# A change to a kernel

A Trainium2 kernel in raw Bass. Each change is traced through the code before it is run; then its result is given, and at the end why.

## The inputs

From the reference program:

~~~python
D_MODEL = 1024
BATCH = 1
SEQ = 2048
DEPTH = 1
PLE_DIM = 256
HEAD_DIM = 64
ATTN_HEADS = 8
KV_HEADS = 2
ATTN_WIDTH = ATTN_HEADS * HEAD_DIM
IDX_HEADS = 4
IDX_DIM = 64
TOPK_MAX = 256
Q_BLOCK = 128
POOL_WINDOWS = (2, 4, 8, 16)
POOL_GROUPS = len(POOL_WINDOWS)
POOL_WIDTH = D_MODEL - ATTN_WIDTH
POOL_GROUP_DIM = POOL_WIDTH // POOL_GROUPS
MIX_WIDTH = ATTN_WIDTH + POOL_WIDTH
D_FF = 4 * D_MODEL
ROPE_THETA = 500000.0
ROT_DIM = HEAD_DIM // 4
EPS = 1e-6
ATTN_SCALE = HEAD_DIM ** -0.5
IDX_SCALE = IDX_DIM ** -0.5
IN_WIDTHS = (ATTN_HEADS * HEAD_DIM,
             KV_HEADS * HEAD_DIM,
             KV_HEADS * HEAD_DIM,
             IDX_HEADS * IDX_DIM,
             IDX_DIM,
             IDX_HEADS,
             POOL_WIDTH)
IN_WIDTH = sum(IN_WIDTHS)
IN_SPLITS = tuple(int(v) for v in np.cumsum(IN_WIDTHS)[:-1])
kernel_name = "hybrid_dsa_pool_parallel_block"
_drawn_inputs = setup_inputs
def setup_inputs(seed: int = 0) -> dict:
    key = jax.random.key(seed)
    ks = jax.random.split(key, 20)
    f32 = jnp.float32
    def nrm(k, shape, fan_in):
        return jax.random.normal(k, shape, f32) * (fan_in ** -0.5)
    def gain(k, n):
        return 1.0 + 0.05 * jax.random.normal(k, (DEPTH, n), f32)
    x = jax.random.normal(ks[0], (BATCH, SEQ, D_MODEL), f32)
    p = jax.random.normal(ks[1], (DEPTH, BATCH, SEQ, PLE_DIM), f32)
    offset = jax.random.randint(ks[2], (BATCH, 1), 0, 4096, dtype=jnp.int32)
    positions = (offset + jnp.arange(SEQ, dtype=jnp.int32)[None, :]).astype(jnp.int32)
    return {
        "x": x,
        "p": p,
        "positions": positions,
        "g_mix_pre": gain(ks[3], D_MODEL),
        "w_in": nrm(ks[4], (DEPTH, D_MODEL, IN_WIDTH), D_MODEL),
        "w_pool": nrm(ks[5], (DEPTH, POOL_GROUPS, POOL_GROUP_DIM, POOL_GROUP_DIM), POOL_GROUP_DIM),
        "pool_scale": 1.0 + 0.1 * jax.random.normal(ks[6], (DEPTH, POOL_WIDTH), f32),
        "w_o": nrm(ks[7], (DEPTH, MIX_WIDTH, D_MODEL), MIX_WIDTH),
        "g_mix_post": gain(ks[8], D_MODEL),
        "g_mlp_pre": gain(ks[9], D_MODEL),
        "w_up": nrm(ks[10], (DEPTH, D_MODEL, D_FF), D_MODEL),
        "w_down": nrm(ks[11], (DEPTH, D_FF, D_MODEL), D_FF),
        "g_mlp_post": gain(ks[12], D_MODEL),
        "w_ple_gate": nrm(ks[13], (DEPTH, D_MODEL, D_MODEL), D_MODEL),
        "w_ple_proj": nrm(ks[14], (DEPTH, PLE_DIM, D_MODEL), PLE_DIM),
        "g_ple_post": gain(ks[15], D_MODEL),
    }
def setup_inputs(seed=0):
    import zlib
    import numpy as np
    out = dict(_drawn_inputs(seed))
    spreads = {}
    factors = {}
    for name, (base, spread) in spreads.items():
        noise = np.random.default_rng([zlib.crc32(name.encode()), seed]).standard_normal(out[name].shape)
        drawn = base * np.exp(spread * noise) if base else spread * noise
        out[name] = __import__('jax').numpy.asarray(drawn.astype(out[name].dtype))
    for name, factor in factors.items():
        out[name] = (out[name] * factor).astype(out[name].dtype)
    return out
~~~

## The kernel

This version passes the check below. Parts that the changes do not touch are left out, as marked.

~~~python
from contextlib import ExitStack
import numpy as np
import concourse.bass as bass
from concourse import mybir
P = 128
F32 = mybir.dt.float32
F32R = mybir.dt.float32r
I32 = mybir.dt.int32
ALU = mybir.AluOpType
ACT = mybir.ActivationFunctionType
AX_X = mybir.AxisListType.X
HEAD = 64
Q_HEADS = 8
KV_HEADS = 2
IDX_HEADS = 4
KEEP = 256
WINDOWS = (2, 4, 8, 16)
HALO = 16
ROT_HALF = 8
THETA = 500000.0
EPS = 1e-6
MASKED = -1.0e30
TAKEN = -3.0e38
ROUND = 12582912.0
TWO_PI = (6.28125, 1.9340515136718750e-3, 2 * np.pi - 6.28125 - 1.9340515136718750e-3)
PI_SAFE = 3.1415925
TILES = 16
STEPS = [(0, 1, P, 2 * P)] + [(i, 2, P * (i + 2), P * (i + 3)) for i in range(1, TILES - 1, 2)] + [(TILES - 1, 1, TILES * P, 0)]
def blocks_of(keys):
    tiles = keys // P
    n = -(-tiles // 4)
    cuts = [tiles * b // n * P for b in range(n + 1)]
    return [(lo, hi - lo) for lo, hi in zip(cuts, cuts[1:])]
class Count:
    def __init__(self, per_group):
        self.per = per_group
        self.before = [sum(per_group[g] * STEPS[g][1] for g in range(n)) for n in range(len(STEPS))]
    def at(self, g, t, k):
        return self.before[g] + t * self.per[g] + k
def hybrid_block(nc, x, p, positions, g_mix_pre, w_in, w_pool, pool_scale, w_o, g_mix_post,
                 g_mlp_pre, w_up, w_down, g_mlp_post, w_ple_gate, w_ple_proj, g_ple_post, out):
    S, D = x.shape[1], x.shape[2]
    T = S // P
    K = D // P
    W_IN = w_in.shape[2]
    FF = w_up.shape[2]
    PLE = p.shape[3]
    KP = PLE // P
    G = len(WINDOWS)
    Z_A, Z_B = 512, 1024
    Z_POOL = W_IN - G * P
    Z_C = Z_POOL - Z_B
    CH = 512
    CT = CH // P
    NCH = S // CH
    FT = FF // P
    QUARTERS = 4
    QF = FT // QUARTERS
    PIECES = 2 * FT
    AHEAD = 3
    ZB = Q_HEADS + IDX_HEADS + 2 * (KV_HEADS + 1)
    NQ = Q_HEADS + IDX_HEADS
    assert (S, D, T, K, FT) == (2048, 1024, 16, 8, 32) and Z_C == HEAD + IDX_HEADS
    h2_dram = nc.dram_tensor("h2_scratch", [S, D], F32, kind="Internal").ap()
    hnT_dram = nc.dram_tensor("hnT_scratch", [P, K, S], F32, kind="Internal").ap()
    q_dram = nc.dram_tensor("q_scratch", [S, NQ * HEAD], F32, kind="Internal").ap()
    pool_dram = nc.dram_tensor("pool_scratch", [P, G, S], F32, kind="Internal").ap()
    with ExitStack() as ctx:
        def alloc(stack):
            return lambda name, shape, dt=F32: stack.enter_context(nc.sbuf_tensor(name, shape, dt))
        def sem(name):
            return ctx.enter_context(nc.semaphore(name))
        bank = ctx.enter_context(nc.psum_tensor("bank", [P, 8, 512], F32))
# ... lines 74 to 112 left out
        sbB = alloc(tile_stack)
        wo_sb = sbB("wo_sb", [P, K, D])
        score = sbB("score", [P, S])
        work = sbB("work", [P, S])
        probs = sbB("probs", [P, 2, S])
        relu = sbB("relu", [P, 2, 512])
        probsT = sbB("probsT", [P, 2, 512])
        mask = sbB("mask", [P, S])
        q_t = sbB("q_t", [P, NQ, 2, HEAD])
        q_parts = sbB("q_parts", [P, NQ, P], F32R)
        mixT_t = sbB("mixT_t", [P, K, P])
        o_sb = sbB("o_sb", [P, Q_HEADS, HEAD])
        x_t = sbB("x_t", [P, D])
        h2_t = sbB("h2_t", [P, D])
        hn2_t = sbB("hn2_t", [P, D])
        hn2T_t = sbB("hn2T_t", [P, K, P])
        g_post_row = sbB("g_post_row", [P, D])
        top8 = sbB("top8", [P, 8])
        block_max = sbB("block_max", [P, 2, 4])
        neg_max = sbB("neg_max", [P, Q_HEADS])
        denom = sbB("denom", [P, Q_HEADS])
        inv_denom = sbB("inv_denom", [P, Q_HEADS])
        ssB = sbB("ssB", [P, 4])
        msB = sbB("msB", [P, 2])
# ... lines 137 to 190 left out
        mixer_step = sem("mixer_step")
# ... lines 192 to 201 left out
        qi_hi = sem("qi_hi")
        qi_lo = sem("qi_lo")
        tail_ld = sem("tail_ld")
        idx_ps = sem("idx_ps")
        relu_rdy = sem("relu_rdy")
        score_step = sem("score_step")
        top_step = sem("top_step")
        mask_rdy = sem("mask_rdy")
        s_ps = sem("s_ps")
        masked_s = sem("masked_s")
        negmax_rdy = sem("negmax_rdy")
        exp_rdy = sem("exp_rdy")
        pT_ps = sem("pT_ps")
# ... lines 215 to 256 left out
        out_st = sem("out_st")
        x_tiles = x[0].rearrange("(t p) d -> t p d", p=P)
        out_tiles = out[0].rearrange("(t p) d -> t p d", p=P)
        top_blocks = [len(blocks_of(g[3])) if g[3] > KEEP else 0 for g in STEPS]
        idx_n = Count([IDX_HEADS * n for n in top_blocks])
        score_n = Count([IDX_HEADS * n + 1 if n else 0 for n in top_blocks])
        top_n = Count([2 * KEEP // 8 + 1 if n else 0 for n in top_blocks])
        head_n = Count([Q_HEADS * len(blocks_of(g[2])) for g in STEPS])
        UP = ((0, 1), (4, 5))
        DOWN = (((4, 5, 6, 7), (0, 1, 2, 3)), ((0, 1, 2, 3), (4, 5, 6, 7)))
        HN = 4
        KS = K // HN
        def split4(ap):
            return ap.rearrange("p (a b) -> p a b", b=P)
        def piece_width(p):
            return P if p % (2 * QF) < QF else 512
        def raw_piece(p):
            load = w_raw[:, p // 2 % 2, :]
            if piece_width(p) == P:
                return load.rearrange("p (k f) -> p k f", f=2 * P)[:, :, (p % 2) * P:(p % 2 + 1) * P]
            return load.rearrange("p (a d) -> p a d", d=512)[:, (p % 2) * 2:(p % 2) * 2 + 2, :]
        def over(cols, width):
            return cols.unsqueeze(2).to_broadcast([P, cols.shape[1], width])
        def twice(ap):
            heads = ap.rearrange("p (a d) -> p a d", d=HEAD)
            return heads.unsqueeze(2).to_broadcast([P, heads.shape[1], 2, HEAD])
        block = ctx.enter_context(nc.Block())
        @block.sync
        def _(sp):
            def row_over_partitions(dst, src):
                return sp.dma_start(dst, src.to_broadcast([P, D]))
            sp.dma_start(pos_i[:], positions[0].rearrange("(t p) -> p t", p=P),
# ... lines 289 to 293 left out
            def load_x(i, u):
                sp.dma_start(x_in[:, u, :], x_tiles[i]).then_inc(x_ld[u], 16)
            def hold():
                sp.nop(nofuse=True)
# ... lines 298 to 410 left out
        def _(pool):
            pool.memset(ident[:], 0.0).then_inc(setup_step, 1)
            pool.memset(causal[:], 0.0).then_inc(setup_step, 1)
            pool.memset(zp[:, :, 0:HALO], 0.0).then_inc(setup_step, 1)
            pool.memset(minus_half[:], -0.5).then_inc(setup_step, 1)
            for n in range(ROT_HALF):
                f = np.float32(THETA) ** np.float32(-2.0 * n / (2 * ROT_HALF))
                pool.memset(freq[:, n:n + 1], float(f)).then_inc(setup_step, 1)
            for g, w in enumerate(WINDOWS):
                pool.memset(edge[:, g, :], 1.0).then_inc(setup_step, 1)
            pool.wait_ge(setup_step, 4 + ROT_HALF + G)
            for g, w in enumerate(WINDOWS):
                for t in range(w - 1):
                    pool.memset(edge[:, g, t:t + 1], float(w) / (t + 1)).then_inc(const_rdy, 1)
            pool.affine_select(out=ident[:], in_=ident[:], compare_op=ALU.not_equal, fill=1.0, base=0,
                               pattern=[[-1, P]], channel_multiplier=1).then_inc(const_rdy, 1)
            pool.affine_select(out=causal[:], in_=causal[:], compare_op=ALU.is_ge, fill=MASKED, base=P,
                               pattern=[[-1, 384]], channel_multiplier=1).then_inc(const_rdy, 1)
            pool.wait_ge(const_rdy, sum(WINDOWS) - G + 2)
            def inv_root(i, u):
                pool.wait_ge(ms_rdy, i + 1)
                nc.gpsimd.tensor_tensor(rstd[:, u:u + 1], ms[:, u:u + 1], minus_half[:], ALU.pow).then_inc(rstd_rdy, 1)
            STEPS = 10
            def mixer(i, first):
                pool.wait_ge(zp_ev, i + 1)
                if not first:
                    pool.wait_ge(y_ps, i)
                W = HALO + P
                done = [0]
                def link(ins):
                    done[0] += 1
                    ins.then_inc(mixer_step, 1)
                    pool.wait_ge(mixer_step, i * STEPS + done[0])
                sums = [sum_a, sum_b, sum_a, sum_b]
                src = zp
                for g in range(G):
                    lo, sh = 2 ** (g + 1) - 1, 2 ** g
                    link(nc.gpsimd.tensor_tensor(sums[g][:, g:G, lo:W], src[:, g:G, lo:W],
                                                 src[:, g:G, lo - sh:W - sh], ALU.add))
                    src = sums[g]
                if first:
                    for g in range(G):
                        edged = sums[g][:, g, HALO:2 * HALO]
                        nc.gpsimd.tensor_tensor(edged, edged, edge[:, g, :], ALU.mult).then_inc(edge_step, 1)
                    pool.wait_ge(edge_step, G)
                for g, w in enumerate(WINDOWS):
                    pool.nop(nofuse=True)
                    link(nc.gpsimd.tensor_scalar(r_pool[:, g, :], sums[g][:, g, HALO:W], 1.0 / w, None, ALU.mult))
                link(nc.gpsimd.tensor_tensor(r_pool[:], r_pool[:], zp[:, :, HALO:W], ALU.subtract))
                pool.nop(nofuse=True)
                link(nc.gpsimd.tensor_copy(zp[:, :, 0:HALO], zp[:, :, P:P + HALO]))
# ... lines 462 to 472 left out
            mixer(T - 1, False)
            def tail_roots(i):
                for n in range(2):
                    pool.wait_ge(msB_rdy, 2 * i + n + 1)
                    nc.gpsimd.tensor_tensor(rstdB[:, n:n + 1], msB[:, n:n + 1], minus_half[:],
                                            ALU.pow).then_inc(rstdB_rdy, 1)
            with pool.Fori(0, T) as i:
                tail_roots(i)
            with pool.Fori(0, NCH) as c:
                for n in range(2 * CT):
                    pool.wait_ge(msC_rdy, 2 * CT * c + n + 1)
                    nc.gpsimd.tensor_tensor(rstdC[:, n:n + 1], msC[:, n:n + 1], minus_half[:],
                                            ALU.pow).then_inc(rstdC_rdy, 1)
        @block.scalar
        def _(act):
            act.wait_ge(turns_rdy, 1)
            nc.scalar.activation(trig[:], turns[:], ACT.Sin).then_inc(trig_rdy, 1)
            def evacuate_z(i, u, stored):
# ... lines 491 to 494 left out
                nc.scalar.activation(zb[:, 0:8, :], bank[:, 2, :].rearrange("p (a d) -> p a d", d=HEAD),
                                     ACT.Copy, scale=HEAD ** -0.5).then_inc(za_ev, 1)
                act.wait_ge(zb_ps, i + 1)
                nc.scalar.copy(zb[:, 12:16, :].rearrange("p (a e) d -> p a e d", e=2), twice(bank[:, 3, 0:128])).then_inc(zb_ev, 1)
# ... lines 499 to 504 left out
            def evacuate_pool(i, first):
                act.wait_ge(zp_ps, i + 1)
                if not first:
                    act.wait_ge(mixer_step, 10 * i)
                nc.scalar.copy(zp[:, :, HALO:], split4(bank[:, 5, :])).then_inc(zp_ev, 1)
            def evacuate_k(i):
                act.wait_ge(kT_ps, i + 1)
                nc.scalar.copy(k_hi[:, :, bass.ts(i, P)], split4(bank[:, 6, 0:3 * P])).then_inc(k_hi_ev, 1)
# ... lines 513 to 534 left out
            def split_queries(i, indexer):
                if indexer:
                    act.wait_ge(qiT_ps, i)
                    nc.scalar.copy(q_parts[:, Q_HEADS:, :], split4(bank[:, 2, :])).then_inc(qi_hi, 1)
                act.wait_ge(qT_ps, i + 1)
                for n in range(2):
                    nc.scalar.copy(q_parts[:, 4 * n:4 * n + 4, :], split4(bank[:, 5 + n, :])).then_inc(q_hi, 1)
            def idx_relu(g, t):
                n = 0
                for o, w in blocks_of(STEPS[g][3]):
                    for h in range(IDX_HEADS):
                        act.wait_ge(idx_ps, idx_n.at(g, t, n + 1))
                        if n >= 2:
                            act.wait_ge(score_step, score_n.at(g, t, n - 1))
                        nc.scalar.activation(relu[:, n % 2, 0:w], bank[:, n % 2, 0:w], ACT.Relu).then_inc(relu_rdy, 1)
                        n += 1
            def tail(i):
                act.wait_ge(oT_ps, i + 1)
                nc.scalar.copy(mixT_t[:, 0:4, :], split4(bank[:, 5, :])).then_inc(mixT_rdy, 1)
                for n in range(2):
                    act.wait_ge(wo_ps, i + 1)
                    nc.scalar.activation(hn2_t[:, n * 512:(n + 1) * 512], bank[:, n, :], ACT.Square,
                                         scale=float(D) ** -0.5, accum_out=ssB[:, n:n + 1]).then_inc(ssB_rdy, 1)
                act.wait_ge(h2_step, 3 * i + 3)
                nc.scalar.activation(hn2_t[:], h2_t[:], ACT.Square, scale=float(D) ** -0.5,
                                     accum_out=ssB[:, 2:3]).then_inc(ssB_rdy, 1)
            def attend(g, t, i):
                keys = STEPS[g][2]
                blks = blocks_of(keys)
                nb = len(blks)
                def exp(h):
                    act.wait_ge(negmax_rdy, Q_HEADS * i + h + 1)
                    nc.scalar.activation(probs[:, h % 2, 0:keys], probs[:, h % 2, 0:keys], ACT.Exp,
                                         bias=neg_max[:, h:h + 1], accum_out=denom[:, h:h + 1]).then_inc(exp_rdy, 1)
                exp(0)
                for h in range(Q_HEADS):
                    if h + 1 < Q_HEADS:
                        exp(h + 1)
                    for b, (o, w) in enumerate(blks):
                        m = h * nb + b
                        act.wait_ge(pT_ps, head_n.at(g, t, m + 1))
                        if m >= 2:
                            act.wait_ge(pv_ps, head_n.at(g, t, m - 1))
                        nc.scalar.copy(probsT[:, m % 2, 0:w], bank[:, 5 + m % 2, 0:w]).then_inc(pT_ev, 1)
            def attn_step(g, t, i):
                split_queries(i, top_blocks[g] > 0)
                if top_blocks[g]:
                    idx_relu(g, t)
                if g > 0:
                    tail(i - 1)
                attend(g, t, i)
            for g, (i0, n, _, _) in enumerate(STEPS):
                if g < 2 or n == 1:
                    for t in range(n):
                        attn_step(g, t, i0 + t)
                else:
                    with act.Fori(0, n) as t:
                        attn_step(g, t, i0 + t)
            tail(T - 1)
            def mlp_chunk(c, first):
                def split(p):
                    if p >= PIECES:
                        return
                    act.wait_ge(raw_ld[p // 2 % 2], 16 * (PIECES // 4 * c + p // 4 + 1))
                    if p >= 4 or not first:
                        act.wait_ge(piece_used, PIECES * c + p - 3)
                    nc.scalar.copy(w_hi[:, p % 4, :].rearrange("p (k f) -> p k f", f=piece_width(p)), raw_piece(p)).then_inc(w_hi_rdy, 1)
                split(0)
                act.wait_ge(hn2T_ld, 16 * c + 16)
                for n in range(HN):
                    ks = slice(KS * n, KS * (n + 1))
                    nc.scalar.copy(hn_hi[:, ks, :], hn_lo[:, ks, :].bitcast(F32)).then_inc(hn_hi_rdy, 1)
                for p in range(1, AHEAD):
                    split(p)
                for n in range(2):
                    act.wait_ge(pT2_ps, 2 * c + n + 1)
                    nc.scalar.copy(pT[:, n, :], bank[:, (3, 7)[n], :]).then_inc(pT2_ev, 1)
                for q in range(QUARTERS):
                    for f in range(QF):
                        split(2 * QF * q + f + AHEAD)
                        F = QF * q + f
                        act.wait_ge(piece_used, PIECES * c + 2 * QF * q + f + 1)
                        if F >= 2 or not first:
                            act.wait_ge(hid_step, 2 * (FT * c + F - 1))
                        nc.scalar.activation(square[:, f % 2, :], bank[:, UP[q % 2][f % 2], :], ACT.Relu).then_inc(relu2_step, 1)
                        act.wait_ge(relu2_step, 2 * (FT * c + F) + 1)
                        nc.scalar.activation(square[:, f % 2, :], square[:, f % 2, :], ACT.Square).then_inc(relu2_step, 1)
                    for d in range(QF):
                        split(2 * QF * q + QF + d + AHEAD)
                for a in range(CT):
                    act.wait_ge(down_ev, 2 * CT * QUARTERS * (c + 1) - CT + a + 1)
                    if a > 0:
                        act.wait_ge(ssC_rdy, 3 * CT * c + a)
                    nc.scalar.activation(junk[:], y[:, a, :], ACT.Square, scale=float(D) ** -0.5,
                                         accum_out=ssC[:, a:a + 1]).then_inc(ssC_rdy, 1)
                for a in range(CT):
                    i = CT * c + a
                    act.wait_ge(out_step, 2 * i)
                    for n in range(2):
                        act.wait_ge(gate_ps, 2 * i + n + 1)
                        nc.scalar.activation(sig[:, n * 512:(n + 1) * 512], bank[:, (2, 4)[n], :],
                                             ACT.Sigmoid).then_inc(sig_rdy, 1)
                    for n in range(2):
                        act.wait_ge(ge_rdy, 2 * i + n + 1)
                        nc.scalar.activation(junk[:, n * 512:(n + 1) * 512], sig[:, n * 512:(n + 1) * 512], ACT.Square,
                                             scale=float(D) ** -0.5, accum_out=ssC[:, CT + n:CT + n + 1]).then_inc(ssC_rdy, 1)
                    act.wait_ge(out_step, 2 * i + 2)
                    act.dma_start(out[0, bass.ts(i, P), :], out_t[:]).then_inc(out_st, 16)
# ... lines 643 to 646 left out
        def _(dve):
# ... lines 648 to 650 left out
            def link(ins):
                done[0] += 1
                ins.then_inc(rot_setup, 1)
                dve.wait_ge(rot_setup, done[0])
# ... lines 655 to 669 left out
            def norm(i, u):
                dve.wait_ge(ss_rdy, i + 1)
                nc.vector.tensor_scalar(ms[:, u:u + 1], ss[:, u:u + 1], EPS, None, ALU.add).then_inc(ms_rdy, 1)
                dve.wait_ge(rstd_rdy, i + 1)
                nc.vector.tensor_scalar(xn[:], x_in[:, u, :], rstd[:, u:u + 1], None, ALU.mult).then_inc(xn_rdy, 1)
# ... lines 675 to 684 left out
            def evacuate_y(i):
                dve.wait_ge(y_ps, i + 1)
                dve.wait_ge(pool_st, 16 * i)
                nc.vector.tensor_tensor(y_pool[:], split4(bank[:, 0, :]), over(pool_scale_col[:], P), ALU.mult).then_inc(y_ev, 1)
# ... lines 689 to 719 left out
            def weigh_scores(g, t, i):
                keys = STEPS[g][3]
                n = 0
                for o, w in blocks_of(keys):
                    for h in range(IDX_HEADS):
                        dve.wait_ge(relu_rdy, idx_n.at(g, t, n + 1))
                        dst, wh = score[:, o:o + w], w_idx[:, i, h:h + 1]
                        if h == 0:
                            nc.vector.tensor_scalar(dst, relu[:, n % 2, 0:w], wh, None, ALU.mult).then_inc(score_step, 1)
                        else:
                            dve.wait_ge(score_step, score_n.at(g, t, n))
                            nc.vector.scalar_tensor_tensor(out=dst, in0=relu[:, n % 2, 0:w], scalar=wh, in1=dst,
                                                           op0=ALU.mult, op1=ALU.add).then_inc(score_step, 1)
                        n += 1
                dve.wait_ge(score_step, score_n.at(g, t, n))
                last = score[:, keys - 2 * P:keys]
                nc.vector.tensor_tensor(last, last, causal[:, bass.ds(P - P * t, 2 * P)], ALU.add).then_inc(score_step, 1)
                dve.wait_ge(score_step, score_n.at(g, t, n + 1))
            def take_top(g, t, rounds):
                keys = STEPS[g][3]
                for r in rounds:
                    src = score if r == 0 else work
                    dve.nop(nofuse=True)
                    nc.vector.max(top8[:], src[:, 0:keys]).then_inc(top_step, 1)
                    dve.wait_ge(top_step, top_n.at(g, t, 2 * r + 1))
                    dve.nop(nofuse=True)
                    nc.vector.match_replace(work[:, 0:keys], top8[:], src[:, 0:keys], TAKEN).then_inc(top_step, 1)
                    dve.wait_ge(top_step, top_n.at(g, t, 2 * r + 2))
            def mask_rest(g, t):
                keys = STEPS[g][3]
                nc.vector.tensor_tensor(work[:, 0:keys], work[:, 0:keys], score[:, 0:keys], ALU.is_equal).then_inc(top_step, 1)
                dve.wait_ge(top_step, top_n.at(g, t, KEEP // 4 + 1))
                nc.vector.tensor_scalar(mask[:, 0:keys], work[:, 0:keys], MASKED, None, ALU.mult).then_inc(mask_rdy, 1)
            def residual(i):
                dve.wait_ge(ssB_rdy, 3 * i + 2)
                nc.vector.tensor_scalar(msB[:, 0:1], ssB[:, 0:1], ssB[:, 1:2], EPS, ALU.add, ALU.add).then_inc(msB_rdy, 1)
                dve.wait_ge(rstdB_rdy, 2 * i + 1)
                dve.wait_ge(h2_st, 16 * i)
                for n in range(2):
                    cols = slice(n * 512, (n + 1) * 512)
                    nc.vector.scalar_tensor_tensor(out=h2_t[:, cols], in0=bank[:, n, :], scalar=rstdB[:, 0:1],
                                                   in1=g_post_row[:, cols], op0=ALU.mult, op1=ALU.mult).then_inc(h2_step, 1)
                dve.wait_ge(h2_step, 3 * i + 2)
                dve.wait_ge(tail_ld, 32 * i + 32)
                nc.vector.tensor_tensor(h2_t[:], h2_t[:], x_t[:], ALU.add).then_inc(h2_step, 1)
            def normalise(i):
                dve.wait_ge(ssB_rdy, 3 * i + 3)
                nc.vector.tensor_scalar(msB[:, 1:2], ssB[:, 2:3], EPS, None, ALU.add).then_inc(msB_rdy, 1)
                dve.wait_ge(rstdB_rdy, 2 * i + 2)
                nc.vector.tensor_scalar(hn2_t[:], h2_t[:], rstdB[:, 1:2], None, ALU.mult).then_inc(hn2_rdy, 1)
            def evacuate_hn2T(i):
                dve.wait_ge(hn2T_ps, i + 1)
                dve.wait_ge(hn2T_st, 16 * i)
                for n in range(2):
                    nc.vector.tensor_tensor(hn2T_t[:, 4 * n:4 * n + 4, :], split4(bank[:, 5 + n, :]),
                                            over(g_mlp_col[:, 4 * n:4 * n + 4], P), ALU.mult).then_inc(hn2T_rdy, 1)
            def mask_head(g, t, i, h):
                blks = blocks_of(STEPS[g][2])
                nb = len(blks)
                dve.wait_ge(pT_ps, head_n.at(g, t, max(h - 1, 0) * nb))
                for b, (o, w) in enumerate(blks):
                    m = h * nb + b
                    dve.wait_ge(s_ps, head_n.at(g, t, m + 1))
                    dve.nop(nofuse=True)
                    nc.vector.tensor_tensor_reduce(out=probs[:, h % 2, o:o + w], in0=bank[:, 2 + m % 3, 0:w],
                                                   in1=mask[:, o:o + w], scale=1.0, scalar=TAKEN, op0=ALU.add,
                                                   op1=ALU.max, accum_out=block_max[:, h % 2, b:b + 1]).then_inc(masked_s, 1)
                dve.wait_ge(masked_s, head_n.at(g, t, (h + 1) * nb))
                nc.vector.tensor_reduce(neg_max[:, h:h + 1], block_max[:, h % 2, 0:nb], AX_X, ALU.max,
                                        negate=True).then_inc(negmax_rdy, 1)
            def outputs(g, t, i):
                dve.wait_ge(pv_ps, head_n.at(g, t, head_n.per[g]))
                nc.vector.reciprocal(inv_denom[:], denom[:]).then_inc(invden_rdy, 1)
                dve.wait_ge(invden_rdy, i + 1)
                nc.vector.tensor_tensor(o_sb[:], bank[:, 7, :].rearrange("p (h d) -> p h d", d=HEAD),
                                        over(inv_denom[:], HEAD), ALU.mult).then_inc(o_rdy, 1)
            def split_queries(i, indexer):
                low = slice(P // 2, P)
                if indexer:
                    dve.wait_ge(qi_hi, i)
                    part = q_parts[low, Q_HEADS:, :]
                    nc.vector.tensor_tensor(part, split4(bank[low, 2, :]), part.bitcast(F32), ALU.subtract).then_inc(qi_lo, 1)
                dve.wait_ge(q_hi, 2 * i + 2)
                for n in range(2):
                    part = q_parts[low, 4 * n:4 * n + 4, :]
                    nc.vector.tensor_tensor(part, split4(bank[low, 5 + n, :]), part.bitcast(F32), ALU.subtract).then_inc(q_lo, 1)
            def attn_step(g, t, i):
                picking = top_blocks[g] > 0
                rounds = range(KEEP // 8 if picking else 0)
                split_queries(i, picking)
                if picking:
                    weigh_scores(g, t, i + 1)
                if g > 0:
                    residual(i - 1)
                take_top(g, t, rounds[:2])
                if g > 0:
                    normalise(i - 1)
                take_top(g, t, rounds[2:5])
                if g > 0:
                    evacuate_hn2T(i - 1)
                take_top(g, t, rounds[5:8])
                for h in range(Q_HEADS):
                    mask_head(g, t, i, h)
                    take_top(g, t, rounds[8 + 3 * h:11 + 3 * h])
                if picking:
                    mask_rest(g, t)
                elif STEPS[g][3]:
                    nc.vector.tensor_copy(mask[:, 0:2 * P], causal[:, 0:2 * P]).then_inc(mask_rdy, 1)
                outputs(g, t, i)
            dve.wait_ge(mixer_step, 10 * T)
            dve.wait_ge(const_rdy, sum(WINDOWS) - G + 2)
            dve.wait_ge(q_st[0], 8 * T)
            dve.wait_ge(q_st[1], 8 * T)
            dve.wait_ge(pool_st, 16 * T)
            dve.wait_ge(wo_ld, 16 * (K + 1))
            nc.vector.memset(mask[:], MASKED).then_inc(mask_rdy, 1)
            dve.wait_ge(mask_rdy, 1)
            nc.vector.tensor_copy(mask[:, 0:P], causal[:, P:2 * P]).then_inc(mask_rdy, 1)
            dve.wait_ge(mask_rdy, 2)
            for g, (i0, n, _, _) in enumerate(STEPS):
                if g < 2 or n == 1:
                    for t in range(n):
                        attn_step(g, t, i0 + t)
                        dve.wait_ge(mask_rdy, min(i0 + t + 3, T + 1))
                else:
                    with dve.Fori(0, n) as t:
# ... lines 846 to 852 left out
            def mlp_chunk(c, first):
                def split(p):
                    if p >= PIECES:
                        return
                    dve.wait_ge(w_hi_rdy, PIECES * c + p + 1)
                    out_p, hi_p = (w[:, p % 4, :].rearrange("p (k f) -> p k f", f=piece_width(p)) for w in (w_lo, w_hi))
                    nc.vector.tensor_tensor(out_p, raw_piece(p), hi_p.bitcast(F32), ALU.subtract).then_inc(w_lo_rdy, 1)
# ... lines 860 to 880 left out
                for q in range(QUARTERS):
                    for f in range(QF):
# ... lines 883 to 885 left out
                        F = QF * q + f
# ... lines 887 to 931 left out
        def _(pe):
# ... lines 933 to 992 left out
            def turn_queries(i, indexer):
                if indexer:
                    pe.wait_ge(qi_ld, 32 * i)
                    for h in range(IDX_HEADS):
                        last = nc.tensor.transpose(bank[:, 2, h * P:(h + 1) * P],
                                                   q_t[:, Q_HEADS + h].rearrange("p e d -> p (e d)"), ident[:])
                    last.then_inc(qiT_ps, 1)
                pe.wait_ge(q_ld, 32 * i + 32)
                for h in range(Q_HEADS):
                    last = nc.tensor.transpose(bank[:, 5 + h // 4, (h % 4) * P:(h % 4 + 1) * P],
                                               q_t[:, h].rearrange("p e d -> p (e d)"), ident[:])
                last.then_inc(qT_ps, 1)
            def exact_product(dst, q, key, o, w):
                nc.tensor.matmul(dst, q_parts[:, q, :], k_hi[:, key, o:o + w], start=True, stop=False)
                return nc.tensor.matmul(dst, q_parts[:, q, :], k_lo[:, key, o:o + w], start=False, stop=True)
            def index(g, t, i):
                pe.wait_ge(qi_lo, i)
                n = 0
                for o, w in blocks_of(STEPS[g][3]):
                    for h in range(IDX_HEADS):
                        if n >= 2:
                            pe.wait_ge(relu_rdy, idx_n.at(g, t, n - 1))
                        exact_product(bank[:, n % 2, 0:w], Q_HEADS + h, 2, o, w).then_inc(idx_ps, 1)
                        n += 1
                pe.wait_ge(relu_rdy, idx_n.at(g, t, n))
            def output_projection(i):
                pe.wait_ge(o_rdy, i + 1)
# ... lines 1020 to 1027 left out
            def transpose_hn2(i):
                pe.wait_ge(hn2_rdy, i + 1)
                transposes((5, 6), hn2_t, hn2T_ps)
                pe.wait_ge(hn2T_rdy, 2 * i + 2)
            def attend(g, t, i):
                keys = STEPS[g][2]
                blks = blocks_of(keys)
                nb = len(blks)
                def scores(h):
                    for b, (o, w) in enumerate(blks):
                        m = h * nb + b
                        if m >= 3:
                            pe.wait_ge(masked_s, head_n.at(g, t, m - 2))
                        exact_product(bank[:, 2 + m % 3, 0:w], h, h // (Q_HEADS // KV_HEADS), o, w).then_inc(s_ps, 1)
                def weigh(h, b):
                    o, w = blks[b]
                    m = h * nb + b
                    kv = h // (Q_HEADS // KV_HEADS)
                    pe.wait_ge(pT_ev, head_n.at(g, t, m + 1))
                    for a in range(w // P):
                        kt = o // P + a
                        last = nc.tensor.matmul(bank[:, 7, h * HEAD:(h + 1) * HEAD], probsT[:, m % 2, a * P:(a + 1) * P],
                                                values[:, kt, HEAD * kv:HEAD * (kv + 1)],
                                                start=(kt == 0), stop=(kt == keys // P - 1))
                    last.then_inc(pv_ps, 1)
                scores(0)
                for h in range(Q_HEADS):
                    if h + 1 < Q_HEADS:
                        scores(h + 1)
                    pe.wait_ge(exp_rdy, Q_HEADS * i + h + 1)
                    for b, (o, w) in enumerate(blks):
                        m = h * nb + b
                        if m >= 2:
                            pe.wait_ge(pT_ev, head_n.at(g, t, m - 1))
                        for a in range(w // P):
                            last = nc.tensor.transpose(bank[:, 5 + m % 2, a * P:(a + 1) * P],
                                                       probs[:, h % 2, o + a * P:o + (a + 1) * P], ident[:])
                        last.then_inc(pT_ps, 1)
                        if b > 0:
                            weigh(h, b - 1)
                    weigh(h, nb - 1)
            def attn_step(g, t, i):
                turn_queries(i, top_blocks[g] > 0)
                if top_blocks[g]:
                    index(g, t, i)
                pe.wait_ge(q_lo, 2 * i + 2)
                if g > 0:
                    output_projection(i - 1)
                    transpose_hn2(i - 1)
                attend(g, t, i)
# ... lines 1078 to 1087 left out
            def split_product(dst, lhs, rhs, first, last):
                for n, (a, b) in enumerate(((0, 0), (0, 1), (1, 0))):
                    ins = nc.tensor.matmul(dst, lhs[a], rhs[b], start=(first and n == 0), stop=(last and n == 2))
                return ins
# ... lines 1092 to 1152 left out
_INS = ["x", "p", "positions", "g_mix_pre", "w_in", "w_pool", "pool_scale", "w_o", "g_mix_post",
        "g_mlp_pre", "w_up", "w_down", "g_mlp_post", "w_ple_gate", "w_ple_proj", "g_ple_post"]
def kernel(**inputs):
# ... lines 1156 to 1159 left out
    for name in _INS:
        a = np.ascontiguousarray(inputs[name])
        arrays[f"in_{name}"] = a
        args.append(nc.dram_tensor(f"in_{name}", a.shape, mybir.dt.from_np(a.dtype), kind="ExternalInput").ap())
    shape = arrays["in_x"].shape
    args.append(nc.dram_tensor("out_h", shape, F32, kind="ExternalOutput").ap())
# ... lines 1166 to 1169 left out
~~~

## The check

Each version is built for the chip and then run in the instruction-level simulator with its race detector on. The run must end, and the outputs must be finite and agree with the reference within bounds. A version can fail by a data race, a semaphore race, a deadlock, NaN or inf, wrong values, a read of memory that it has not written, or a refusal by the build. The simulator fills memory that was never written with NaN and refuses most reads of bytes that still belong to an earlier tile.

## Change 1, to the kernel above

~~~diff
--- before.py
+++ after.py
@@ -20,7 +20,7 @@
 THETA = 500000.0
 EPS = 1e-6
 MASKED = -1.0e30
-TAKEN = -3.0e38
+LEAST = -3.0e38
 ROUND = 12582912.0
 TWO_PI = (6.28125, 1.9340515136718750e-3, 2 * np.pi - 6.28125 - 1.9340515136718750e-3)
 PI_SAFE = 3.1415925
@@ -31,6 +31,11 @@
     n = -(-tiles // 4)
     cuts = [tiles * b // n * P for b in range(n + 1)]
     return [(lo, hi - lo) for lo, hi in zip(cuts, cuts[1:])]
+ROUNDS = 32
+PICK = 1 + 4 * ROUNDS + 8
+ROUND_CUTS = (0, 2, 5, 8, 12, 16, 20, 24, 28, 32, 32, 32)
+def counted_by_act(keys):
+    return keys // P // 2 * P
 class Count:
     def __init__(self, per_group):
         self.per = per_group
@@ -118,6 +123,7 @@
         relu = sbB("relu", [P, 2, 512])
         probsT = sbB("probsT", [P, 2, 512])
         mask = sbB("mask", [P, S])
+        kept = sbB("kept", [P, S])
         q_t = sbB("q_t", [P, NQ, 2, HEAD])
         q_parts = sbB("q_parts", [P, NQ, P], F32R)
         mixT_t = sbB("mixT_t", [P, K, P])
@@ -127,7 +133,14 @@
         hn2_t = sbB("hn2_t", [P, D])
         hn2T_t = sbB("hn2T_t", [P, K, P])
         g_post_row = sbB("g_post_row", [P, D])
-        top8 = sbB("top8", [P, 8])
+        threshold = sbB("threshold", [P, 1], I32)
+        flip = sbB("flip", [P, 1], I32)
+        next_up = sbB("next_up", [P, 1], I32)
+        toggled = sbB("toggled", [P, 1], I32)
+        too_few = sbB("too_few", [P, 1])
+        at_least = sbB("at_least", [P, 1])
+        below = sbB("below", [P, 1])
+        above = sbB("above", [P, 1])
         block_max = sbB("block_max", [P, 2, 4])
         neg_max = sbB("neg_max", [P, Q_HEADS])
         denom = sbB("denom", [P, Q_HEADS])
@@ -205,7 +218,9 @@
         idx_ps = sem("idx_ps")
         relu_rdy = sem("relu_rdy")
         score_step = sem("score_step")
-        top_step = sem("top_step")
+        pick_step = sem("pick_step")
+        below_rdy = sem("below_rdy")
+        raised = sem("raised")
         mask_rdy = sem("mask_rdy")
         s_ps = sem("s_ps")
         masked_s = sem("masked_s")
@@ -260,7 +275,9 @@
         top_blocks = [len(blocks_of(g[3])) if g[3] > KEEP else 0 for g in STEPS]
         idx_n = Count([IDX_HEADS * n for n in top_blocks])
         score_n = Count([IDX_HEADS * n + 1 if n else 0 for n in top_blocks])
-        top_n = Count([2 * KEEP // 8 + 1 if n else 0 for n in top_blocks])
+        pick_n = Count([PICK if n else 0 for n in top_blocks])
+        raised_n = Count([1 if n else 0 for n in top_blocks])
+        round_n = Count([ROUNDS if n else 0 for n in top_blocks])
         head_n = Count([Q_HEADS * len(blocks_of(g[2])) for g in STEPS])
         UP = ((0, 1), (4, 5))
         DOWN = (((4, 5, 6, 7), (0, 1, 2, 3)), ((0, 1, 2, 3), (4, 5, 6, 7)))
@@ -268,6 +285,8 @@
         KS = K // HN
         def split4(ap):
             return ap.rearrange("p (a b) -> p a b", b=P)
+        def rounds_of(part):
+            return range(ROUND_CUTS[part], ROUND_CUTS[part + 1])
         def piece_width(p):
             return P if p % (2 * QF) < QF else 512
         def raw_piece(p):
@@ -430,7 +449,7 @@
             def inv_root(i, u):
                 pool.wait_ge(ms_rdy, i + 1)
                 nc.gpsimd.tensor_tensor(rstd[:, u:u + 1], ms[:, u:u + 1], minus_half[:], ALU.pow).then_inc(rstd_rdy, 1)
-            STEPS = 10
+            MIXER_STEPS = 10
             def mixer(i, first):
                 pool.wait_ge(zp_ev, i + 1)
                 if not first:
@@ -440,7 +459,7 @@
                 def link(ins):
                     done[0] += 1
                     ins.then_inc(mixer_step, 1)
-                    pool.wait_ge(mixer_step, i * STEPS + done[0])
+                    pool.wait_ge(mixer_step, i * MIXER_STEPS + done[0])
                 sums = [sum_a, sum_b, sum_a, sum_b]
                 src = zp
                 for g in range(G):
@@ -476,8 +495,22 @@
                     pool.wait_ge(msB_rdy, 2 * i + n + 1)
                     nc.gpsimd.tensor_tensor(rstdB[:, n:n + 1], msB[:, n:n + 1], minus_half[:],
                                             ALU.pow).then_inc(rstdB_rdy, 1)
-            with pool.Fori(0, T) as i:
-                tail_roots(i)
+            def raise_threshold(g, t):
+                pool.wait_ge(pick_step, pick_n.at(g, t, 4 + 4 * ROUNDS))
+                nc.gpsimd.tensor_tensor(threshold[:], threshold[:], toggled[:], ALU.add).then_inc(raised, 1)
+            for g, (i0, n, _, _) in enumerate(STEPS):
+                def attn_step(t):
+                    if g > 0:
+                        tail_roots(i0 + t - 1)
+                    if top_blocks[g]:
+                        raise_threshold(g, t)
+                if g < 2 or n == 1:
+                    for t in range(n):
+                        attn_step(t)
+                else:
+                    with pool.Fori(0, n) as t:
+                        attn_step(t)
+            tail_roots(T - 1)
             with pool.Fori(0, NCH) as c:
                 for n in range(2 * CT):
                     pool.wait_ge(msC_rdy, 2 * CT * c + n + 1)
@@ -548,13 +581,24 @@
                             act.wait_ge(score_step, score_n.at(g, t, n - 1))
                         nc.scalar.activation(relu[:, n % 2, 0:w], bank[:, n % 2, 0:w], ACT.Relu).then_inc(relu_rdy, 1)
                         n += 1
-            def tail(i):
+            def count_below(g, t, rounds):
+                if not top_blocks[g]:
+                    return
+                n = counted_by_act(STEPS[g][3])
+                for k in rounds:
+                    act.wait_ge(pick_step, pick_n.at(g, t, 1 + 4 * k))
+                    if k > 0:
+                        act.wait_ge(below_rdy, round_n.at(g, t, k))
+                    nc.scalar.activation(relu[:].rearrange("p a b -> p (a b)")[:, 0:n], score[:, 0:n], ACT.Sign, scale=-1.0,
+                                         bias=threshold[:].bitcast(F32), accum_out=below[:]).then_inc(below_rdy, 1)
+            def tail_sums(i):
                 act.wait_ge(oT_ps, i + 1)
                 nc.scalar.copy(mixT_t[:, 0:4, :], split4(bank[:, 5, :])).then_inc(mixT_rdy, 1)
                 for n in range(2):
                     act.wait_ge(wo_ps, i + 1)
                     nc.scalar.activation(hn2_t[:, n * 512:(n + 1) * 512], bank[:, n, :], ACT.Square,
                                          scale=float(D) ** -0.5, accum_out=ssB[:, n:n + 1]).then_inc(ssB_rdy, 1)
+            def tail_norm(i):
                 act.wait_ge(h2_step, 3 * i + 3)
                 nc.scalar.activation(hn2_t[:], h2_t[:], ACT.Square, scale=float(D) ** -0.5,
                                      accum_out=ssB[:, 2:3]).then_inc(ssB_rdy, 1)
@@ -568,9 +612,11 @@
                                          bias=neg_max[:, h:h + 1], accum_out=denom[:, h:h + 1]).then_inc(exp_rdy, 1)
                 exp(0)
                 for h in range(Q_HEADS):
-                    if h + 1 < Q_HEADS:
-                        exp(h + 1)
+                    rounds = rounds_of(3 + h)
                     for b, (o, w) in enumerate(blks):
+                        count_below(g, t, rounds[len(rounds) * b // nb:len(rounds) * (b + 1) // nb])
+                        if b == nb - 1 and h + 1 < Q_HEADS:
+                            exp(h + 1)
                         m = h * nb + b
                         act.wait_ge(pT_ps, head_n.at(g, t, m + 1))
                         if m >= 2:
@@ -581,7 +627,10 @@
                 if top_blocks[g]:
                     idx_relu(g, t)
                 if g > 0:
-                    tail(i - 1)
+                    tail_sums(i - 1)
+                    tail_norm(i - 1)
+                for part in range(3):
+                    count_below(g, t, rounds_of(part))
                 attend(g, t, i)
             for g, (i0, n, _, _) in enumerate(STEPS):
                 if g < 2 or n == 1:
@@ -590,7 +639,8 @@
                 else:
                     with act.Fori(0, n) as t:
                         attn_step(g, t, i0 + t)
-            tail(T - 1)
+            tail_sums(T - 1)
+            tail_norm(T - 1)
             def mlp_chunk(c, first):
                 def split(p):
                     if p >= PIECES:
@@ -735,20 +785,65 @@
                 last = score[:, keys - 2 * P:keys]
                 nc.vector.tensor_tensor(last, last, causal[:, bass.ds(P - P * t, 2 * P)], ALU.add).then_inc(score_step, 1)
                 dve.wait_ge(score_step, score_n.at(g, t, n + 1))
-            def take_top(g, t, rounds):
+            def search(g, t, rounds):
+                if not top_blocks[g]:
+                    return
                 keys = STEPS[g][3]
-                for r in rounds:
-                    src = score if r == 0 else work
-                    dve.nop(nofuse=True)
-                    nc.vector.max(top8[:], src[:, 0:keys]).then_inc(top_step, 1)
-                    dve.wait_ge(top_step, top_n.at(g, t, 2 * r + 1))
-                    dve.nop(nofuse=True)
-                    nc.vector.match_replace(work[:, 0:keys], top8[:], src[:, 0:keys], TAKEN).then_inc(top_step, 1)
-                    dve.wait_ge(top_step, top_n.at(g, t, 2 * r + 2))
-            def mask_rest(g, t):
+                n = counted_by_act(keys)
+                limit = threshold[:].bitcast(F32)
+                def at(k):
+                    return pick_n.at(g, t, k)
+                for k in rounds:
+                    if k == 0:
+                        nc.vector.memset(threshold[:], 0).then_inc(pick_step, 1)
+                    dve.wait_ge(pick_step, at(1 + 4 * k))
+                    nc.vector.tensor_scalar(work[:, n:keys], score[:, n:keys], limit, n / 2 - KEEP, ALU.is_ge, ALU.add,
+                                            accum_out=at_least[:]).then_inc(pick_step, 1)
+                    dve.wait_ge(pick_step, at(2 + 4 * k))
+                    dve.wait_ge(below_rdy, round_n.at(g, t, k + 1))
+                    nc.vector.scalar_tensor_tensor(out=too_few[:], in0=below[:], scalar=0.5, in1=at_least[:],
+                                                   op0=ALU.mult, op1=ALU.is_gt).then_inc(pick_step, 1)
+                    dve.wait_ge(pick_step, at(3 + 4 * k))
+                    if k == 0:
+                        nc.vector.tensor_scalar(flip[:], too_few[:], -1.0, None, ALU.mult).then_inc(pick_step, 1)
+                        dve.wait_ge(pick_step, at(4))
+                        nc.vector.tensor_scalar(threshold[:], flip[:], 1 << 30, None, ALU.bitwise_xor).then_inc(pick_step, 1)
+                    else:
+                        nc.vector.tensor_scalar(toggled[:], too_few[:], float(2 ** (31 - k)), float(2 ** (31 - k) // 2),
+                                                ALU.mult, ALU.add).then_inc(pick_step, 1)
+                        dve.wait_ge(pick_step, at(4 + 4 * k))
+                        nc.vector.tensor_tensor(threshold[:], threshold[:], toggled[:], ALU.bitwise_xor).then_inc(pick_step, 1)
+            def settle(g, t):
                 keys = STEPS[g][3]
-                nc.vector.tensor_tensor(work[:, 0:keys], work[:, 0:keys], score[:, 0:keys], ALU.is_equal).then_inc(top_step, 1)
-                dve.wait_ge(top_step, top_n.at(g, t, KEEP // 4 + 1))
+                dve.wait_ge(pick_step, pick_n.at(g, t, 1 + 4 * ROUNDS))
+                nc.vector.tensor_scalar(work[:, 0:keys], score[:, 0:keys], threshold[:].bitcast(F32), 0.0, ALU.is_gt, ALU.add,
+                                        accum_out=above[:]).then_inc(pick_step, 1)
+                nc.vector.tensor_scalar(next_up[:], flip[:], 2.0, 1.0, ALU.mult, ALU.add).then_inc(pick_step, 1)
+                dve.wait_ge(pick_step, pick_n.at(g, t, 3 + 4 * ROUNDS))
+                nc.vector.scalar_tensor_tensor(out=toggled[:], in0=above[:], scalar=float(KEEP), in1=next_up[:],
+                                               op0=ALU.is_ge, op1=ALU.mult).then_inc(pick_step, 1)
+            def select(g, t):
+                keys = STEPS[g][3]
+                base = 4 + 4 * ROUNDS
+                limit = threshold[:].bitcast(F32)
+                dve.wait_ge(raised, raised_n.at(g, t, 1))
+                nc.vector.tensor_scalar(work[:, 0:keys], score[:, 0:keys], limit, 0.0, ALU.is_gt, ALU.add,
+                                        accum_out=above[:]).then_inc(pick_step, 1)
+                dve.wait_ge(pick_step, pick_n.at(g, t, base + 1))
+                nc.vector.tensor_scalar(work[:, 0:keys], score[:, 0:keys], limit, None, ALU.is_equal).then_inc(pick_step, 1)
+                dve.wait_ge(pick_step, pick_n.at(g, t, base + 2))
+                nc.vector.tensor_tensor_scan(kept[:, 0:keys], work[:, 0:keys], work[:, 0:keys], above[:],
+                                             ALU.add, ALU.max).then_inc(pick_step, 1)
+                dve.wait_ge(pick_step, pick_n.at(g, t, base + 3))
+                nc.vector.scalar_tensor_tensor(out=work[:, 0:keys], in0=kept[:, 0:keys], scalar=float(KEEP), in1=work[:, 0:keys],
+                                               op0=ALU.is_gt, op1=ALU.mult).then_inc(pick_step, 1)
+            def write_mask(g, t):
+                keys = STEPS[g][3]
+                base = 8 + 4 * ROUNDS
+                dve.wait_ge(pick_step, pick_n.at(g, t, base))
+                nc.vector.scalar_tensor_tensor(out=work[:, 0:keys], in0=score[:, 0:keys], scalar=threshold[:].bitcast(F32),
+                                               in1=work[:, 0:keys], op0=ALU.is_lt, op1=ALU.add).then_inc(pick_step, 1)
+                dve.wait_ge(pick_step, pick_n.at(g, t, base + 1))
                 nc.vector.tensor_scalar(mask[:, 0:keys], work[:, 0:keys], MASKED, None, ALU.mult).then_inc(mask_rdy, 1)
             def residual(i):
                 dve.wait_ge(ssB_rdy, 3 * i + 2)
@@ -782,7 +877,7 @@
                     dve.wait_ge(s_ps, head_n.at(g, t, m + 1))
                     dve.nop(nofuse=True)
                     nc.vector.tensor_tensor_reduce(out=probs[:, h % 2, o:o + w], in0=bank[:, 2 + m % 3, 0:w],
-                                                   in1=mask[:, o:o + w], scale=1.0, scalar=TAKEN, op0=ALU.add,
+                                                   in1=mask[:, o:o + w], scale=1.0, scalar=LEAST, op0=ALU.add,
                                                    op1=ALU.max, accum_out=block_max[:, h % 2, b:b + 1]).then_inc(masked_s, 1)
                 dve.wait_ge(masked_s, head_n.at(g, t, (h + 1) * nb))
                 nc.vector.tensor_reduce(neg_max[:, h:h + 1], block_max[:, h % 2, 0:nb], AX_X, ALU.max,
@@ -805,24 +900,26 @@
                     nc.vector.tensor_tensor(part, split4(bank[low, 5 + n, :]), part.bitcast(F32), ALU.subtract).then_inc(q_lo, 1)
             def attn_step(g, t, i):
                 picking = top_blocks[g] > 0
-                rounds = range(KEEP // 8 if picking else 0)
                 split_queries(i, picking)
                 if picking:
                     weigh_scores(g, t, i + 1)
                 if g > 0:
                     residual(i - 1)
-                take_top(g, t, rounds[:2])
+                search(g, t, rounds_of(0))
                 if g > 0:
                     normalise(i - 1)
-                take_top(g, t, rounds[2:5])
+                search(g, t, rounds_of(1))
                 if g > 0:
                     evacuate_hn2T(i - 1)
-                take_top(g, t, rounds[5:8])
+                search(g, t, rounds_of(2))
                 for h in range(Q_HEADS):
                     mask_head(g, t, i, h)
-                    take_top(g, t, rounds[8 + 3 * h:11 + 3 * h])
+                    search(g, t, rounds_of(3 + h))
+                    if picking and h == Q_HEADS - 2:
+                        settle(g, t)
                 if picking:
-                    mask_rest(g, t)
+                    select(g, t)
+                    write_mask(g, t)
                 elif STEPS[g][3]:
                     nc.vector.tensor_copy(mask[:, 0:2 * P], causal[:, 0:2 * P]).then_inc(mask_rdy, 1)
                 outputs(g, t, i)
~~~

### Trace

1. Hunks in order.
- `TAKEN` renamed `LEAST`, same value.
- New constants: `ROUNDS` 32, `PICK` = 1+128+8 = 137, `ROUND_CUTS`, `counted_by_act`.
- New SBUF tile `kept` [P, S].
- `top8` replaced by eight [P, 1] tiles; `threshold`, `flip`, `next_up`, `toggled` are I32.
- `top_step` replaced by `pick_step`, `below_rdy`, `raised`, with counters `pick_n`, `raised_n`, `round_n`; helper `rounds_of`.
- Pool: local `STEPS` renamed `MIXER_STEPS`; `tail_roots` interleaved with `raise_threshold`.
- ACT: `count_below` (reads `score`, `threshold`; writes `relu`, `below`); `tail` split; `exp(h + 1)` moved into the block loop.
- DVE: `search`, `settle`, `select`, `write_mask` replace `take_top` and `mask_rest`; the `top_step` waits go with them.

2. Space. `kept` adds 2048×4 = 8 KiB per partition. The printed tiles of this stack come to about 126 KiB, but lines 74 to 112 are left out, so the total cannot be formed.

3. Shapes. `STEPS`: g=0 is (0,1,128,256), g=1 is (1,2,384,512), g=7 is (13,2,1920,2048), g=8 is (15,1,2048,0). Picking runs for g=1..7, 14 tiles. `counted_by_act` gives 256 at 512 keys and 1024 at 2048, which exactly fills `relu` (2×512). `n / 2 - KEEP` is −128 and 256.

4. `pick_step` count per tile. The memset gives 1. Round k gives four: `at_least` 2+4k, `too_few` 3+4k, `flip` or `toggled` 4+4k, threshold 5+4k. Round 31 ends at 129. `settle` gives 130, 131, 132, and Pool waits for `4 + 4 * ROUNDS` = 132. `select` gives 133..136, `write_mask` waits for 136 and gives 137 = `PICK`. Totals are 14×137 = 1918, `below_rdy` 14×32 = 448, `raised` 14. `ROUND_CUTS` spreads rounds 0-1, 2-4, 5-7, then four each for h=0..5, none for h=6, 7. The counts agree.

5. Can the new coupling deadlock before `attend`? DVE order for i=1: `weigh_scores`, `residual(0)`, rounds 0-1, `normalise(0)`. ACT order: `idx_relu`, `tail_sums(0)`, `tail_norm(0)`, rounds 0-7. DVE round 0 needs `below_rdy` 1, so ACT must pass `tail_norm`, which waits `h2_step` 3, produced by `residual(0)` ahead of round 0. `normalise` needs `ssB_rdy` 3, already given. `evacuate_hn2T` needs PE's `transpose_hn2`, which needs only `hn2_rdy` from `normalise`. Pool does `tail_roots(0)` (needs `msB_rdy` 2 from `normalise`), then `raise_threshold`. No cycle forms here.

6. Inside `attend`, g=1, keys 384, nb=1. DVE: `mask_head(0)`, rounds 8-11, `mask_head(1)`. ACT: `exp(0)`, rounds 8-11, `exp(1)`, copy m=0. `exp(1)` needs `negmax_rdy` of head 1. `mask_head(1)` waits `pT_ps` at offset 0 and `s_ps` 2; PE issues `scores(1)` before its `exp_rdy` wait. `mask_head(2)` waits `pT_ps` offset 1, the head 0 transposes, needing `exp(0)` only; its `s_ps` comes from `scores(2)`, after `weigh(0, 0)`, which needs copy m=0, which follows `exp(1)`. All satisfied. For nb=4, g=7: one round per block, `exp(h + 1)` at b=3 after round 8+4h+3; `scores(h + 1)` m≥3 waits `masked_s` m−2, from `mask_head(h)` or earlier blocks of `mask_head(h + 1)`. `mask_head(h + 1)` waits for the transposes of head h−1, whose `pT_ev` m−1 copies precede ACT's head h work. The chain advances each trip.

7. `threshold`. ACT reads it in round k after `pick_step` 1+4k, the value set by the previous write. DVE rewrites it after `dve.wait_ge(below_rdy, round_n.at(g, t, k + 1))` and `at(3 + 4 * k)`. Pool's add follows 132, and `select` waits `raised`. The next tile's memset follows the `base + 1` wait in `write_mask`. Every write has its reader fenced off.

8. `below`, `at_least`, `too_few`, `toggled`. ACT overwrites `below` in round k+1 after 5+4k, later than DVE's read at 3+4k. `toggled` in `settle` follows the wait on 129 and 131. `flip` is written in round 0 before `next_up` reads it. `above` in `select` is rewritten after `raised`, which implies 132. All are written before first read.

9. `relu` as junk output. Does round 0 overwrite `relu` while `weigh_scores` reads it? ACT waits for the memset's count, and the memset is issued after `dve.wait_ge(score_step, score_n.at(g, t, n + 1))`, so those reads are complete. ACT-to-ACT junk writes are separated by `act.wait_ge(below_rdy, ...)` for k>0. The next tile's `idx_relu` n=0 has no `below_rdy` wait, but it waits `idx_ps`, behind `qi_lo` from DVE, which had already waited `below_rdy` 32. `score` is rewritten by DVE after the same wait.

10. `mask` and `work`. `write_mask` writes `mask` after `mask_head(7)` waited on `masked_s`. The `work` writes are chained by `pick_step`. The `Fori` tail wait on `mask_rdy` is in left-out lines 846 to 852.

11. Bit search values. too_few means below/2 > at_least. With Sign(threshold − score) summed and no ties, the count at or above is n/2 − below/2 + count_dve, so too_few is count < 256, provided the accumulator adds `n / 2 - KEEP` once with the `ALU.add` reduce; the Trainium skill does not say how the second scalar enters the accumulator. Round 0: `flip` is 0 or −1, threshold becomes 0x40000000 (2.0) or 0xBFFFFFFF (about −2). Round k toggles bit 31−k if too few and bit 30−k always; 1.5×2^30 is exact in fp32 and fits int32. Round 31: 2^0 // 2 = 0. For the positive branch round 1 can move to 0x60000000, finite; reaching exponent 0xFF needs 256 scores above about 2^127, which cannot occur. In the negative branch 0xDFFFFFFF is finite, and masked scores of −1e30 bound the descent: tile i+1=2 has rows with 257..384 live keys, at least 256. No NaN threshold arises.

12. Ties on the ACT side. A score equal to the threshold counts one half. If the 256th score lies in ACT's part, the test at that value reads 255.5, too few, and the search ends one ulp below. `settle` then finds `above` ≥ 256 and sets `toggled` to `next_up`, +1 for positive and −1 for negative bits, both one ulp upward. The Trainium skill, GPSIMD Engine Reference, states that a tensor_tensor add with all operands one 32-bit integer dtype is exact, which both I32 tiles meet. With a tie group at zero (all four relu terms zero), threshold 0 counts ACT's zeros as halves; the negative branch then climbs to 0x80000001, and the −1 gives −0.0, equal to zero, if subnormal thresholds are compared faithfully. `select` runs a count from `above` over the equal keys and drops those beyond 256, keeping lowest indices.

13. Operand legality. Pool touches SBUF only. The xor ops have I32 inputs and output; the Trainium skill, DVE scalar operands page, states that raw-bit mode takes an immediate as a raw 32-bit pattern, so `1 << 30` is right. All SBUF inputs start at partition 0. `Sign` is listed among table functions.

14. Weighing. Counts match, no wait cycle was found, and no unordered access appeared. The residual risks are a builder refusal of mixed-dtype ops, the 8 KiB of space, and subnormal handling in zero ties. The riskiest new access is ACT's junk write to `relu`, closed by `act.wait_ge(pick_step, pick_n.at(g, t, 1 + 4 * k))` behind the `score_step` wait. The forecast is a pass.

Verdict before the run: it passes the check (chance of passing: 60 in 100).

### Result

The version deadlocked.

~~~text
DeadlockException: Deadlock detected!
simulate(): machine quiescent with 12 timeline(s) still parked — deadlock:
  Core 0: DVE waits for ACT, ACT waits for PE, PE waits for DVE.
  The program has branches, so an instruction said to be still to come may never run.
  Core 0: DVE is stuck at I-11636 (TensorScalarPtr, kernel.py:804): below_rdy (Sem148) is 329 and must be >= 330. ACT I-3926 (Activation, kernel.py:592) adds 1 on each pass of its loop, and ACT is stuck in that loop at I-3994; 63 more instructions would add to it.
  Core 0: ACT is stuck at I-3994 (TensorCopy, kernel.py:624): pT_ps (Sem155) is 184 and must be >= 185. PE I-17356 (Matmult, kernel.py:1160) would add 1, but comes 5 instructions after I-17347, where PE is stuck; 95 more instructions would add to it.
  Core 0: PE is stuck at I-17347 (Matmult, kernel.py:1103): masked_s (Sem152) is 188 and must be >= 189. DVE I-23509 (ISA, kernel.py:879) adds 1 on each pass of its loop, and DVE is stuck in that 
~~~

## Trying a fix

The last line is cut inside the DVE's position. `head_n.before` for g=6 is 184: `pT_ps` 185 is head 0's first transpose, and `masked_s` 189 is head 1's first masked block. Ten picked tiles give 320, so `below_rdy` 330 is round 9. With 13 key tiles `nb` is 4. PE's `scores(1)` at m=7 needs count m-2=5, from `mask_head(1)`. DVE reaches that only after rounds 8 to 11, but ACT did round 8 at b=0 and now waits for a transpose behind `scores(1)`. The `count_below` slice per block set this off; g=7 shares it, while `nb` up to 3 needs only head 0. ACT must supply all of head h's rounds before its first copy. Moving the call leaves bank reuse intact.

~~~diff
--- before.py
+++ after.py
@@ -613,7 +613,6 @@
                 exp(0)
                 for h in range(Q_HEADS):
-                    rounds = rounds_of(3 + h)
+                    count_below(g, t, rounds_of(3 + h))
                     for b, (o, w) in enumerate(blks):
-                        count_below(g, t, rounds[len(rounds) * b // nb:len(rounds) * (b + 1) // nb])
                         if b == nb - 1 and h + 1 < Q_HEADS:
                             exp(h + 1)
~~~

ACT finishes rounds 8+4h to 11+4h before any copy of head h, with no PE progress needed. DVE then enters `mask_head(h + 1)`, which frees the banks for `scores(h + 1)`; PE reaches the transposes, and `exp(h + 1)` at the last block has its maximum. Every count stays the same and no space is added. The remaining risk is a value fault that the deadlock hid, in ties, the accumulator's seed or the integer steps. Chance of passing: 85 in 100.

The patched version passed the check.

The run confirms that the cycle is gone and that outputs and race detection pass; the patched version was not run on a chip. It cures the fault by freeing head h's rounds from the copies. It gives up spreading rounds between copies, also at `nb` 2 and 3, where the old slice was safe. "ACT must supply all of head h's rounds before its first copy" is too strong: PE's order of `scores` and transposes is another place to mend.

## Why change 1 failed

The rule comes from the code: a `wait_ge` holds back everything after it in that engine's stream. Before the change these PE lines were safe because `take_top` waited on no other engine, so DVE always reached the next head's masking. The cycle holds on every schedule, so a chip would hang too (not run); the Trainium skill, Debugging Trainium Hangs, names unsatisfiable semaphore waits as a cause of hangs.

The trace in hindsight. Step 6 went wrong. It noted that `scores(h + 1)` waits on `masked_s` "from `mask_head(h)` or earlier blocks of `mask_head(h + 1)`" and closed with "The chain advances each trip." It checked the `pT_ps` wait inside `mask_head(h + 1)` but not the `search` rounds ahead of that function on DVE. It also placed ACT's rounds one per block without noting that each round after the first sits behind a `pT_ps` wait for head h.

Running h=0 with numbers at nb=4 would have shown it: m=7 needs offset 5, beyond head 0's four blocks. With nb ≤ 3 the largest offset is 3, inside head 0, so the nb=1 case that the step walked head by head could not show it. The first picked four-block group is g=6, not g=7, the one that the step looked at. Step 14's "no wait cycle was found" rests on step 6.

To carry over. When a change makes one engine's filler work wait on a second engine inside a pipelined loop, write out the streams of all three engines with real semaphore values for the first shape whose block count exceeds the number of rotating PSUM banks. For each wait, check what stands ahead of its producer in the producer's stream.
